# A change to a kernel

A Trainium2 kernel in raw Bass. Each change is traced through the code before it is run; then its result is given, and at the end why.

## The inputs

From the reference program:

~~~python
D_MODEL = 1024
BATCH = 1
SEQ = 512
DEPTH = 1
ATTN_HEADS = 8
ATTN_HEAD_DIM = 64
ATTN_V_DIM = 2 * ATTN_HEAD_DIM
ATTN_QBLOCK = 128
LAMBDA_BASE = 0.8
LAMBDA_SCALE = 0.6
LAMBDA_DECAY = 0.3
NUM_BUCKETS = 32
MAX_DISTANCE = 128
SSM_EXPAND = 2
D_INNER = SSM_EXPAND * D_MODEL
SSM_HEAD_DIM = 64
SSM_HEADS = D_INNER // SSM_HEAD_DIM
SSM_GROUPS = 8
SSM_HEADS_PER_GROUP = SSM_HEADS // SSM_GROUPS
D_STATE = 128
CONV_WIDTH = 4
SSM_CHUNK = 128
CONV_DIM = D_INNER + 2 * SSM_GROUPS * D_STATE
N_BRANCHES = 2
N_EXPERTS = 32
TOP_K = 4
D_EXPERT = D_MODEL
SWIGLU_LIMIT = 7.0
SWIGLU_ALPHA = 1.702
MOE_BLOCK = 128
RMS_EPS = 1e-6
SSM_EPS = 1e-5
Q_COLS = ATTN_HEADS * 2 * ATTN_HEAD_DIM
K_COLS = ATTN_HEADS * 2 * ATTN_HEAD_DIM
V_COLS = ATTN_HEADS * ATTN_V_DIM
Z_COLS = D_INNER
XBC_COLS = CONV_DIM
DT_COLS = SSM_HEADS
GATE_COLS = N_BRANCHES * D_MODEL
IN_COLS = Q_COLS + K_COLS + V_COLS + Z_COLS + XBC_COLS + DT_COLS + GATE_COLS
~~~

The reference program's inputs, by name, type and shape:

~~~text
x: float32 [1, 512, 1024]
g_mix: float32 [1, 1024]
w_in: float32 [1, 1024, 11296]
q_norm_g: float32 [1, 64]
k_norm_g: float32 [1, 64]
lambda_q1: float32 [1, 64]
lambda_k1: float32 [1, 64]
lambda_q2: float32 [1, 64]
lambda_k2: float32 [1, 64]
attn_sub_g: float32 [1, 128]
rel_bias: float32 [32, 8]
w_attn_o: float32 [1, 1024, 1024]
conv_w: float32 [1, 4, 4096]
conv_b: float32 [1, 4096]
dt_bias: float32 [1, 32]
a_log: float32 [1, 32]
d_skip: float32 [1, 32]
ssm_norm_g: float32 [1, 2048]
w_ssm_o: float32 [1, 2048, 1024]
w_out: float32 [1, 1024, 1024]
g_ffn: float32 [1, 1024]
w_router: float32 [1, 1024, 32]
b_router: float32 [1, 32]
w1: float32 [1, 32, 1024, 2048]
b1: float32 [1, 32, 2048]
w2: float32 [1, 32, 1024, 1024]
b2: float32 [1, 32, 1024]
~~~

## The kernel

This version passes the check below. Parts that the changes do not touch are left out, as marked.

~~~python
import math
from contextlib import ExitStack
import numpy as np
import concourse.bass as bass
from concourse import mybir
F32 = mybir.dt.float32
F32R = mybir.dt.float32r
I32 = mybir.dt.int32
U32 = mybir.dt.uint32
ALU = mybir.AluOpType
ACT = mybir.ActivationFunctionType
AX = mybir.AxisListType.X
P = 128
D = 1024
T = 512
KT = D // P
NT = T // P
HEADS = 8
HD = 64
HPG = 4
SSM_H = 32
GW = 256
# ... lines 23 to 27 left out
GRAW, GSPLIT = 2, 2
# ... lines 29 to 31 left out
def piece_count(i, m):
    return m + (3 if isinstance(i, int) and i == 0 and m < TILE_PIECES else 1)
def piece_ahead(i, m):
    if isinstance(i, int) and i == 0:
        return FIRST_PIECES[FIRST_PIECES.index(m) + GSPLIT]
    return m + GSPLIT
MIX_ORDER = (0, 1, 2, 4, 5, 6, 7, 3, 8, 9, 10, 11)
MIX_EARLY = 7
# ... lines 40 to 45 stand in the diff
NBIG = NSM = E // 2
NPAIR = NBIG - 1
# ... lines 48 to 54 left out
PLACE = {"S": [("S", n) if m == 1 else ("B", n) for m, n in STEP],
# ... lines 56 to 98 left out
class Signal:
    def __init__(self, sem, per_step=1, unit=1, base=0):
        self.sem, self.per_step, self.unit = sem, per_step, unit
        self.first = base + (1 if unit == 1 else 0)
    def at(self, step, k):
        assert k > 0 or self.first or not isinstance(step, int) or step > 0
        return step * (self.per_step * self.unit) + (k * self.unit + self.first)
def prime(eng, *signals):
    for s in signals:
        eng.sem_inc(s.sem, 1)
class Again:
    def __init__(self, sem, base):
        self.sem, self.base = sem, base
    def at(self, n):
        return self.base + n
class Chain:
    def __init__(self, sem, per_step=0):
        self.sem, self.per_step, self.base, self.n = sem, per_step, 0, 0
# ... lines 117 to 119 left out
    def link(self, ins):
        self.n += 1
        ins.then_inc(self.sem, 1)
        at = self.base + self.n
        self.eng.wait_ge(self.sem, at if self.step is None else self.step * self.per_step + at)
# ... lines 125 to 131 left out
        self.t, self.size, self.at = tensor, size, 0
    def reset(self, at=0):
        self.at = at
# ... lines 135 to 146 left out
def bcast_inner(ap, n):
    return ap.unsqueeze(2).to_broadcast([ap.shape[0], ap.shape[1], n])
def bcast_mid(ap, n):
    return ap.unsqueeze(1).to_broadcast([ap.shape[0], n, ap.shape[1]])
DVE_LINKS, ACT_LINKS = 32, 25
def decoder_layer(nc, x, small, consts, onehot_rows, gffn, rel_bias, par, w_mix, w_dt, w_tail, w_rt, w1, w2, b12,
                  tok_ids, pads, out):
    with ExitStack() as ctx:
        def sb(name, shape, dt=F32):
            return ctx.enter_context(nc.sbuf_tensor(name, shape, dt))
        def sem(name):
            return ctx.enter_context(nc.semaphore(name))
        def sig(name, per_step=1, unit=1):
            return Signal(sem(name), per_step, unit)
        h2_rows = nc.dram_tensor("h2_rows", (T, D), F32, kind="Internal").ap()
# ... lines 162 to 174 stand in the diff
        keep_base = nc.sbuf_base - 4 * 23552
        smalls = sb("smalls", [P, N_SMALL])
        cst = sb("cst", [P, N_CONST])
        eps = sb("eps", [P, 4])
# ... lines 179 to 185 left out
        ident, tri, after, ones, block_ones = cn("ident"), cn("tri"), cn("after"), cn("ones"), cn("block")
        loop_mem, keep_mem = Arena(big, 24576), Arena(keep, 23552)
# ... lines 188 to 202 left out
        aux = sb("aux", [P, 2048])
        aux_base = nc.sbuf_base - 4 * 2048
# ... lines 205 to 211 left out
        decay = ext_mem.take(HPG, P)
# ... lines 213 to 216 left out
        xd = ext_mem.take(GW)
        st = sb("st", [P, 32])
        yn = sb("yn", [P, GW])
        yn_of = (yn[:], sq[:, 1, 0:GW], sq[:, 1, GW:2 * GW], yn[:])
        at_diff = (slice(0, P), slice(P, 3 * P), slice(0, 3 * P), slice(0, T))
        biasT = sb("biasT", [P, GW])
        dT = loop_mem.take(NT, T)
        ez = loop_mem.take(GW)
# ... lines 225 to 244 stand in the diff
        dtv = sb("dtv", [P, NT, SSM_H])
        a_all = sb("a_all", [P, NT, SSM_H])
        eacum = sb("eacum", [P, NT, SSM_H])
        wend = sb("wend", [P, NT, SSM_H])
        eaend = sb("eaend", [P, NT, SSM_H])
        consts_in, x_in, wdt_in = sem("consts_in"), [sem(f"x_in{t}") for t in range(NT)], sem("wdt_in")
        ident_in, small_in, dist_in = sem("ident_in"), sem("small_in"), sem("dist_in")
# ... lines 252 to 260 stand in the diff
        bias_in = sig("bias_in", 1, 16)
        proj_done = sig("proj_done", 10)
# ... lines 263 to 268 left out
        sums_ready = sig("sums_ready", 2)
        root_ready = sig("root_ready", 2)
# ... lines 271 to 279 stand in the diff
        ydiag_ready, y_read, y_ready, yn_ready = (sig("ydiag_ready", 4), sig("y_read", 4), sig("y_ready", 4),
                                                  sig("yn_ready", 4))
        osq_ready, osum_ready, oroot_ready = sig("osq_ready"), sig("osum_ready"), sig("oroot_ready")
# ... lines 283 to 296 left out
        hot_ready, hot_used, table_ready, slots_ready = (sem("hot_ready"), sem("hot_used"), Again(dtp_ready, 1),
# ... lines 298 to 317 left out
        gidx_ready, sidx_ready, pickb_ready, picks_ready = (sig("gidx_ready"), sig("sidx_ready"), sig("pickb_ready"),
# ... lines 319 to 364 left out
        iota_i, mask, before, total = rt.take(NID).bitcast(I32), rt.take(NT, E), rt.take(NT, E), rt.take(E)
# ... lines 366 to 408 left out
        spare_used = [sig("spare_used0"), sig("spare_used1"),
# ... lines 410 to 412 left out
        ybidx_ready, ysidx_ready = (Signal(conv_ready.sem, base=HEADS * 4),
                                      Signal(silu_ready.sem, base=HEADS * 4))
        bias_ready = sem("bias_ready")
        x_rows = x.rearrange("a s d -> (a s) d")
        with nc.Block() as block:
# ... lines 418 to 426 left out
            def _(sp):
# ... lines 428 to 440 left out
                sp.dma_start(dT.rearrange("p a b -> p (a b)")[:, 0:KT * SSM_H], w_dt).then_inc(wdt_in, 16)
# ... lines 442 to 447 left out
                for n in range(2):
                    sp.dma_start(pick_rows[2 * E * n:2 * E * (n + 1)], consts[0:2 * E, o:o + w]).then_inc(pick_in, 16)
# ... lines 450 to 459 left out
                    load(p)
# ... lines 461 to 472 stand in the diff
                    sp.dma_start(biasT[:], bias_rows[bass.ds(i + 1, 1)].rearrange("a p n -> (a p) n")).then_inc(bias_in.sem, 16)
# ... lines 474 to 479 stand in the diff
                sp.wait_ge(ydiag_ready.sem, ydiag_ready.at(HEADS - 1, 4))
# ... lines 481 to 502 stand in the diff
                        pool.wait_ge(ydiag_ready.sem, ydiag_ready.at(i, u))
                        pool.wait_ge(y_read.sem, y_read.at(i, u))
                        xv = xb[:, u, 0:GW].rearrange("p (h c) -> p h c", h=HPG)
                        for dst, src in ((xdt, heads(dtv, u)), (xw, heads(wend, u))):
                            pool.tensor_tensor(dst.rearrange("p (h c) -> p h c", h=HPG), xv,
                                               bcast_inner(src, HD), ALU.mult)
                        dsk = SMALL["d_skip"][0]
# ... lines 510 to 519 stand in the diff
                prime(act, sigz_ready, phi_ready, ghi_ready, sigm_ready, mhi_ready, taps_ready, silu_ready, proj_read, root_ready, m0_read, decay_ready, exp_ready, yn_ready,
                      osq_ready, oroot_ready, xh_ready, ah_ready, sl_ready, yrow_ready, xsm_ready, sls_ready, as_ready,
# ... lines 522 to 526 left out
                def mean_square(t):
# ... lines 528 to 532 left out
                    act.activation(st[:, t:t + 1], st[:, t:t + 1], ACT.Exp, scale=-0.5).then_inc(rms_ready, 1)
                def high(t):
                    for half in range(2):
                        act.wait_ge(hT_read, 2 * t + half + 1)
                        r = (slice(None), slice(4 * half, 4 * half + 4), slice(t * P, (t + 1) * P))
                        act.activation(h_hi[r], hT[r], ACT.Copy).then_inc(hhi_ready, 1)
                def split(j, p):
                    act.wait_ge(piece_in[p % MRAW].sem, piece_in[p % MRAW].at(j, p // MRAW + 1))
                    apart(act, eps_ready)
                    if p >= 6:
                        act.wait_ge(proj_done.sem, proj_done.at(j, 0))
                        act.activation(vz_hi[:, (p - 6) * D:(p - 5) * D], mraw[:, p % MRAW], ACT.Copy).then_inc(
                            phi_ready.sem, 1)
                        return
                    if p >= 3:
                        act.wait_ge(proj_done.sem, proj_done.at(j, p - 2))
                    elif not isinstance(j, int) or j > 0:
                        act.wait_ge(proj_done.sem, proj_done.at(j - 1, p + 4))
                    act.activation(wm_hi[p % MSPLIT][:].rearrange("p a b -> p (a b)"), mraw[:, p % MRAW],
                                   ACT.Copy).then_inc(phi_ready.sem, 1)
                def tap(j, n):
                    act.wait_ge(proj_done.sem, proj_done.at(j, n + 1))
                    if n == 3:
                        act.wait_ge(ydiag_ready.sem, ydiag_ready.at(j, 0))
                    elif not isinstance(j, int):
                        act.wait_ge(m0_ready.sem, m0_ready.at(j - 1, 4))
                        if n == 2:
                            act.wait_ge(m1_ready.sem, m1_ready.at(j - 1, 7))
                    apart(act, eps_ready)
                    p0 = j * NPAR
                    act.activation(conv[:, n], proj_b[n % 2][:], ACT.Identity,
                                   scale=par_sb[:, bass.ds(p0 + (4 * n + 3), 1)],
                                   bias=par_sb[:, bass.ds(p0 + (16 + n), 1)]).then_inc(taps_ready.sem, 1)
# ... lines 566 to 578 left out
                act.activation(ez[:, 0:SSM_H], sm("a_log"), ACT.Exp).then_inc(lam_ready, 1)
# ... lines 580 to 584 left out
                act.wait_ge(dt_read, 1)
                ch.link(act.activation(eacum[:], wend[:], ACT.Exp, scale=-1.0))
                act.activation(eacum[:], eacum[:], ACT.Ln, bias=1.0).then_inc(dt_read, 1)
                act.wait_ge(dist_out, 16)
                tap(0, 1)
# ... lines 590 to 598 stand in the diff
                ch = act_loop
                def body(i, more):
# ... lines 601 to 604 left out
                    def squares(n):
                        act.wait_ge(proj_done.sem, proj_done.at(i, 5 + n))
                        act.wait_ge(scores_ready.sem, scores_ready.at(i, 0))
                        act.wait_ge(m1_read.sem, m1_read.at(i, 0))
                        ch.link(act.activation(qk[:, n], proj_b[n][:], ACT.Copy))
                        act.activation(sq[:, n], proj_b[n][:], ACT.Square).then_inc(proj_read.sem, 1)
                    def root(n):
                        act.wait_ge(sums_ready.sem, sums_ready.at(i, n + 1))
                        ch.link(act.activation(sq[:, n], s_b[n][:], ACT.Ln, bias=eps[:, 0:1], scale=1.0 / HD))
                        act.activation(sq[:, n], sq[:, n], ACT.Exp, scale=-0.5).then_inc(root_ready.sem, 1)
                    def take_vz(t):
                        act.wait_ge(proj_done.sem, proj_done.at(i, 7 + t))
                        if t:
                            act.wait_ge(z_ready.sem, z_ready.at(i, t))
                        else:
                            act.wait_ge(m1_ready.sem, m1_ready.at(i, 0))
                            act.wait_ge(y_ready.sem, y_ready.at(i, 0))
                        ch.link(act.activation(vz[:, t], proj_b[t % 2][:, 0:VZ], ACT.Copy))
                        act.activation(ez, proj_b[t % 2][:, P:VZ], ACT.Exp, scale=-1.0).then_inc(proj_read.sem, 1)
                        act.wait_ge(proj_read.sem, proj_read.at(i, 3 + t))
                        ch.link(act.activation(ez, ez, ACT.Ln, bias=1.0))
                        act.activation(ez, ez, ACT.Exp, scale=-1.0).then_inc(sigz_ready.sem, 1)
                    def take_xb(u):
                        act.wait_ge(m0_ready.sem, m0_ready.at(i, u + 1))
# ... lines 629 to 637 stand in the diff
                        act.wait_ge(max_ready.sem, max_ready.at(i, u + 1))
                        for m in range(2):
                            ins = act.activation(L[:, m, 0:n], L[:, m, 0:n], ACT.Exp, bias=st[:, 8 + m:9 + m],
                                                 accum_out=st[:, 10 + m:11 + m])
                        ins.then_inc(exp_ready.sem, 1)
                    def take_diff(us, k):
                        act.wait_ge(m0_ready.sem, m0_ready.at(i, k))
                        act.wait_ge(m1_ready.sem, m1_ready.at(i, 0))
# ... lines 646 to 649 left out
                    def norm_y(u, k):
                        act.wait_ge(y_ready.sem, y_ready.at(i, u + 1))
                        act.wait_ge(m0_ready.sem, m0_ready.at(i, k))
# ... lines 653 to 655 left out
                        act.activation(yn_of[u], ybuf, ACT.Copy, scale=st[:, 16:17]).then_inc(yn_ready.sem, 1)
                    def mix_high(a, b):
                        for n in MIX_ORDER[a:b]:
                            act.activation(mix_hi[:, 2 * n:2 * n + 2], mixT[:, 2 * n:2 * n + 2], ACT.Copy).then_inc(
                                mixhi_ready, 1)
                    def take_y(u, k):
                        act.wait_ge(m0_ready.sem, m0_ready.at(i, k))
# ... lines 663 to 712 left out
                    else:
                        take_y(0, 7)
                        act.wait_ge(graw_in[0].sem, graw_in[0].at(0, landed_raw(0, 2)))
                        act.wait_ge(proj_done.sem, proj_done.at(i, 10))
                        act.activation(g_hi[0][:].rearrange("p a b -> p (a b)"), first_raw, ACT.Copy).then_inc(
# ... lines 718 to 724 left out
                    act.wait_ge(m1_ready.sem, m1_ready.at(i, 8))
                    act.activation(sq[:, 0], m1_b[:], ACT.Square).then_inc(osq_ready.sem, 1)
# ... lines 727 to 730 left out
                    act.wait_ge(osum_ready.sem, osum_ready.at(i, 1))
                    ch.link(act.activation(sq[:, 1], s_b[0][:], ACT.Ln, bias=eps[:, 0:1], scale=1.0 / P))
                    act.activation(sq[:, 1], sq[:, 1], ACT.Exp, scale=-0.5).then_inc(oroot_ready.sem, 1)
# ... lines 734 to 738 left out
            def _(dve):
                prime(dve, plo_ready, glo_ready, mlo_ready, conv_ready, z_ready, qk_ready, m1_read, logits_ready, max_ready, diff_ready, cbm_ready,
                      mix_ready, y_read, y_ready, attn_out_read, ssm_out_read, merged_ready, xl_ready,
                      al_ready, u_ready, act_ready, us_ready, acts_ready)
                dve.sem_inc(glo_ready.sem, len(GATES))
                ch = dve_step
                ch.start(dve)
                dve.memset(eps[:, 0:1], RMS_EPS)
                dve.memset(eps[:, 1:2], SSM_EPS).then_inc(eps_ready, 1)
                def scale_x(t):
                    dve.wait_ge(rms_ready, t + 1)
                    xt = xin[:, t * D:(t + 1) * D]
                    dve.tensor_scalar(xt, xt, st[:, t:t + 1], None, ALU.mult).then_inc(h_ready, 1)
                def take_hT(t):
                    for half in range(2):
# ... lines 754 to 757 left out
                        dve.tensor_tensor(hT[:, 4 * half:4 * half + 4, t * P:(t + 1) * P],
                                          hT_bank(b)[:].rearrange("p (a b) -> p a b", a=4),
                                          bcast_inner(smalls[:, 4 * half:4 * half + 4], P), ALU.mult).then_inc(hT_read, 1)
                def low(t):
                    r = (slice(None), slice(None), slice(t * P, (t + 1) * P))
                    dve.wait_ge(hhi_ready, 2 * (t + 1))
                    dve.tensor_tensor(h_lo[r], hT[r], h_hi[r].bitcast(F32), ALU.subtract).then_inc(hlo_ready, 1)
                def split(j, p):
# ... lines 766 to 771 left out
                    dve.tensor_tensor(lo, mraw[:, p % MRAW], hi.bitcast(F32), ALU.subtract).then_inc(plo_ready.sem, 1)
# ... lines 773 to 794 left out
                dve.wait_ge(dtp_ready, 1)
                dve.tensor_copy(diff, m0_b[:]).then_inc(dtp_read, 1)
# ... lines 797 to 814 left out
                dproj = m1_b[:, 0:NT * SSM_H].rearrange("p (c h) -> p c h", c=NT)
                ch.link(dve.tensor_tensor(dtv[:], dproj, bcast_mid(sm("dt_bias"), NT), ALU.add))
                ch.link(dve.tensor_scalar(a_all[:], dtv[:], -1.0, None, ALU.mult))
                ch.link(dve.tensor_scalar(eaend[:], dtv[:], 0.0, None, ALU.max))
                dve.tensor_tensor(wend[:], dtv[:], a_all[:], ALU.max).then_inc(dt_read, 1)
                dve.wait_ge(dt_read, 2)
# ... lines 821 to 831 stand in the diff
                dve.tensor_tensor(wend[:], wend[:], dtv[:], ALU.mult).then_inc(decays_ready, 1)
# ... lines 833 to 836 left out
                def body(i, more):
# ... lines 838 to 845 left out
                    def masked_cb(u):
                        dve.wait_ge(m1_ready.sem, m1_ready.at(i, 2 * u + 1))
                        dve.wait_ge(mix_ready.sem, mix_ready.at(i, u))
                        dve.tensor_tensor(cbm, m1_b[:, 0:P], tri, ALU.mult).then_inc(m1_read.sem, 1)
                    def logits(u):
# ... lines 851 to 853 left out
                        dve.wait_ge(scores_ready.sem, scores_ready.at(i, u + 1))
# ... lines 855 to 866 left out
                    def make_mix(u):
                        dve.wait_ge(decay_ready.sem, decay_ready.at(i, u + 1))
                        dve.wait_ge(m1_read.sem, m1_read.at(i, 2 * u + 1))
                        dve.wait_ge(ydiag_ready.sem, ydiag_ready.at(i, u))
                        dve.tensor_tensor(mix, decay, bcast_mid(cbm, HPG), ALU.mult).then_inc(mix_ready.sem, 1)
                    def make_diff(u, k):
                        n, to = (u + 1) * P, diff[:, at_diff[u]]
                        dve.wait_ge(exp_ready.sem, exp_ready.at(i, u + 1))
                        dve.wait_ge(m0_ready.sem, m0_ready.at(i, k))
# ... lines 876 to 878 left out
                        dve.scalar_tensor_tensor(out=to, in0=L[:, 1, 0:n], scalar=st[:, 13:14],
                                                 in1=to, op0=ALU.mult, op1=ALU.add).then_inc(
# ... lines 881 to 956 left out
                    else:
                        dve.wait_ge(ghi_ready.sem, ghi_ready.at(0, piece_count(0, 2)))
                        dve.tensor_tensor(g_lo[0][:].rearrange("p a b -> p (a b)"), first_raw,
                                          g_hi[0][:].rearrange("p a b -> p (a b)").bitcast(F32),
                                          ALU.subtract).then_inc(glo_ready.sem, 1)
                        for n, p in enumerate(MIX_ORDER[0:MIX_EARLY]):
                            rows_ = (slice(None), slice(2 * p, 2 * p + 2))
                            dve.wait_ge(mixhi_ready, n + 1)
                            dve.tensor_tensor(mix_lo[rows_], mixT[rows_], mix_hi[rows_].bitcast(F32),
                                              ALU.subtract).then_inc(mixlo_ready, 1)
                    dve.wait_ge(oroot_ready.sem, oroot_ready.at(i, 1))
                    dve.scalar_tensor_tensor(out=attnT[:, bass.ds(i, 1), :].rearrange("p a b -> p (a b)"),
                                             in0=m1_b[:], scalar=sm("subg"), in1=sq[:, 1], op0=ALU.mult,
# ... lines 970 to 973 left out
                        assert ch.n == ch.per_step, ("links per step", ch.n)
# ... lines 975 to 981 stand in the diff
                for b in range(2 * NT):
# ... lines 983 to 986 left out
                    for k in range(4):
                        c = t * D + (4 * half + k) * P
                        ins = pe.transpose(hT_bank(b)[:, k * P:(k + 1) * P], xin[:, c:c + P], ident)
# ... lines 990 to 996 left out
                def project_dt():
# ... lines 998 to 1004 left out
                    ins.then_inc(dtp_ready, 1)
                def sum_dt():
                    pe.wait_ge(pick_in, 32)
                    pe.wait_ge(dtp_read, 1)
                    for t in range(NT):
                        ins = pe.matmul(m1_b[:, t * SSM_H:(t + 1) * SSM_H], diff[:, t * P:(t + 1) * P], pick_rows[:],
                                        start=True, stop=True)
# ... lines 1012 to 1020 stand in the diff
                            pe.wait_ge(proj_read.sem, proj_read.at(j, 0) - 1)
                    elif use < 2:
                        pe.wait_ge(proj_read.sem, proj_read.at(j, 0))
                    elif use < 6:
                        pe.wait_ge(conv_ready.sem, conv_ready.at(j, use - 1))
                    else:
                        pe.wait_ge(proj_read.sem, proj_read.at(j, use - 5))
                def project(j, n, k0=0, k1=KT):
                    if k0 == 0:
# ... lines 1030 to 1036 stand in the diff
                                            stop=(k == KT - 1 and w is lo))
                    if k1 == KT:
                        ins.then_inc(proj_done.sem, 1)
                project_dt()
                pe.wait_ge(hlo_ready, NT)
                project(0, 0)
                sum_dt()
                project(0, 1)
                pe.wait_ge(a_ready, 1)
                pe.wait_ge(consts_in, 64)
                av = a_all[:].rearrange("p c h -> p (c h)")
# ... lines 1048 to 1057 stand in the diff
                        pe.wait_ge(plo_ready.sem, plo_ready.at(i, PIECES))
                        hi, lo = (w[:].rearrange("p (a b) -> p a b", a=KT) for w in (vz_hi, vz_lo))
                        for k in range(KT):
                            for h, w in ((h_hi, hi), (h_hi, lo), (h_lo, hi)):
                                ins = pe.matmul(proj_b[t % 2][:, 0:VZ], h[:, k, t * P:(t + 1) * P], w[:, k],
                                                start=(k == 0 and h is h_hi and w is hi),
                                                stop=(k == KT - 1 and h is h_lo))
                        ins.then_inc(proj_done.sem, 1)
                    def turn_xb(u):
# ... lines 1067 to 1069 left out
                        for n in range(3):
                            ins = pe.transpose(m0_b[:, n * P:(n + 1) * P], conv[:, n, u * P:(u + 1) * P], ident)
                        ins.then_inc(m0_ready.sem, 1)
                    def sum_squares(n):
                        pe.wait_ge(proj_read.sem, proj_read.at(i, n + 1))
                        if n == 0:
# ... lines 1076 to 1086 stand in the diff
                            pe.wait_ge(qk_ready.sem, qk_ready.at(i, 2))
                            pe.wait_ge(root_ready.sem, root_ready.at(i, 2))
# ... lines 1089 to 1093 left out
                        ins.then_inc(scores_ready.sem, 1)
                    def cb(u):
# ... lines 1096 to 1099 left out
                        pe.matmul(m1_b[:, 0:P], conv[:, 2, c], conv[:, 3, c], start=True, stop=True).then_inc(
                            m1_ready.sem, 1)
                    def y_and_state(u):
                        pe.wait_ge(y_read.sem, y_read.at(i, u))
                        pe.wait_ge(mix_ready.sem, mix_ready.at(i, u + 1))
                        pe.wait_ge(xs_ready.sem, xs_ready.at(i, u + 1))
# ... lines 1106 to 1112 left out
                        ins.then_inc(ydiag_ready.sem, 1)
                        if u < NT - 1:
                            pe.wait_ge(m1_read.sem, m1_read.at(i, 2 * u + 1))
                            pe.matmul(m1_b[:, P:P + GW], xb[:, u, 2 * P:3 * P], xw, start=True, stop=True).then_inc(
                                m1_ready.sem, 1)
                    def turn_diff(u, n, k):
                        pe.wait_ge(diff_ready.sem, diff_ready.at(i, u + 1))
                        pe.wait_ge(m0_read.sem, m0_read.at(i, k))
                        for j in range(n):
                            ins = pe.transpose(m0_b[:, j * P:(j + 1) * P], diff[:, j * P:(j + 1) * P], ident)
                        ins.then_inc(m0_ready.sem, 1)
                    def turn_y(u, k):
                        pe.wait_ge(yn_ready.sem, yn_ready.at(i, u + 2))
                        pe.wait_ge(m0_read.sem, m0_read.at(i, k))
                        for v in range(2):
                            for j in range(2):
# ... lines 1129 to 1135 stand in the diff
                    project(i, 5)
                    turn_xb(1)
# ... lines 1138 to 1144 stand in the diff
                    cb(1)
# ... lines 1146 to 1158 stand in the diff
                    cb(3)
                    turn_diff(2, 3, 5)
                    scores(3)
                    project(i + 1, 1)
                    turn_y(0, 6)
                    y_and_state(3)
                    project(i + 1, 2, 0, KT // 2)
# ... lines 1166 to 1173 left out
                    ins.then_inc(m1_ready.sem, 1)
# ... lines 1175 to 1179 left out
                    pe.matmul(s_b[0][:], ones, sq[:, 0], start=True, stop=True).then_inc(osum_ready.sem, 1)
# ... lines 1181 to 1225 left out
            def _(sp):
# ... lines 1227 to 1281 left out
                def freed(j, kind, p):
# ... lines 1283 to 1296 left out
                    of, i = PLACE[before[0]][before[1]]
                    if before[0] == "B" and isinstance(n, int) and n == NPAIR:
                        of, i = "S", KT + before[1]
# ... lines 1300 to 1362 left out
            def _(pe):
# ... lines 1364 to 1441 left out
                def positions(t):
                    pe.wait_ge(mask_ready, t + 1)
                    to = bank[6][:, (NT + t) * E:(NT + t + 1) * E]
# ... lines 1445 to 1566 left out
                def unit(j, kind, p):
                    m, n = STEP[p]
                    of, i = PLACE[kind][p]
# ... lines 1570 to 1678 left out
            def _(act):
                def split(i, m):
                    act.wait_ge(proj_done.sem, proj_done.at(HEADS, len(GATES)))
                    act.wait_ge(graw_in[m % GRAW].sem, graw_in[m % GRAW].at(i, landed_raw(i, m)))
                    act.activation(g_hi[m % GSPLIT][:].rearrange("p a b -> p (a b)"), graw[:, m % GRAW],
                                   ACT.Copy).then_inc(ghi_ready.sem, 1)
                def split_out(k, used):
                    of, landed_, n = wout_raw(k)
                    act.wait_ge(gpiece_used.sem, gpiece_used.at(0, used))
                    act.wait_ge(landed_.sem, n)
                    act.activation(wout_hi[k][:], of, ACT.Copy).then_inc(ghi_ready.sem, 1)
                def ahead(i, m):
# ... lines 1691 to 1696 left out
                    act.activation(g_hi[n % GSPLIT][:].rearrange("p a b -> p (a b)"), graw[:, n % GRAW],
                                   ACT.Copy).then_inc(ghi_ready.sem, 1)
                def split_mix(a, b):
                    for n in MIX_ORDER[a:b]:
                        act.activation(mix_hi[:, 2 * n:2 * n + 2], mixT[:, 2 * n:2 * n + 2], ACT.Copy).then_inc(
# ... lines 1702 to 1708 left out
                def body(i):
                    for j in range(2):
                        m = j * TILE_PIECES
                        for g in range(2):
# ... lines 1713 to 1719 stand in the diff
                                act.wait_ge(gpiece_used.sem, gpiece_used.at(i, m + g + 1))
                                act.activation(sg[:, g], bank[g][:], ACT.Sigmoid).then_inc(sigm_ready.sem, 1)
                                ahead(i, m + g)
                        for n in (3, 4) if isinstance(i, int) and i == j == 0 else (2, 3, 4):
                            ahead(i, m + n)
                        if isinstance(i, int) and i == KT // 2 - 1 and j == 1:
# ... lines 1726 to 1730 left out
                        act.activation(merged_hi[r].rearrange("p a b -> p (a b)"),
                                       mergedT[r].rearrange("p a b -> p (a b)"), ACT.Copy).then_inc(mhi_ready.sem, 1)
# ... lines 1733 to 1742 left out
                for t in range(NT):
# ... lines 1744 to 1747 left out
                    act.activation(ms, ms, ACT.Exp, scale=-0.5).then_inc(rstd_ready.sem, 1)
# ... lines 1749 to 1751 left out
                    act.activation(h2, h2, ACT.Copy, scale=ms).then_inc(h2_ready.sem, 1)
                    act.wait_ge(h2_ready.sem, h2_ready.at(t + 1))
                    act.dma_start(h2_rows[t * P:(t + 1) * P, :], h2).then_inc(h2_out[t % 2], 16)
                    if t == 1:
                        act.wait_ge(bias_scaled, 4)
                        for r in (0, 2 * E):
                            act.activation(bias_hl[r:r + E, :], b12_raw[r:r + E, :], ACT.Copy).then_inc(bias_hi_ready, 1)
                ch.end()
                def split_at(u, s, r, count):
# ... lines 1761 to 1763 left out
                    act.activation(w_hi[:, s], raw[r], ACT.Copy).then_inc(hi_ready, 1)
                def split(j, kind, p):
                    of, i = PLACE[kind][p]
# ... lines 1767 to 1858 left out
            def _(dve):
                def split(i, m):
# ... lines 1861 to 1866 left out
                    of = wout_raw(m)[0] if isinstance(i, int) and i == KT // 2 else graw[:, m % GRAW]
# ... lines 1868 to 2018 left out
                def split(j, kind, p):
                    of, i = PLACE[kind][p]
                    assert of == "B"
                    split_at(b_unit(j, i), (KT + i) % SPLIT, slot_of(j, kind, p))
                def low(b, hi, lo, ready, done):
# ... lines 2024 to 2340 left out
    return bass.AP(tensor=rows.tensor, offset=rows.offset + (P - 1), ap=[[GL, HEADS], [-1, P], [1, 2 * P]])
# ... lines 2342 to 2366 left out
def lay_out(i):
# ... lines 2368 to 2371 left out
    parts = {"g_mix": cols(i["g_mix"]), "qg": np.tile(i["q_norm_g"][0], 2)[:, None],
# ... lines 2373 to 2421 left out
~~~

## The check

Each version is built for the chip and then run in the instruction-level simulator with its race detector on. The run must end, and the outputs must be finite and agree with the reference within bounds. A version can fail by a data race, a semaphore race, a deadlock, NaN or inf, wrong values, a read of memory that it has not written, or a refusal by the build. The simulator fills memory that was never written with NaN and refuses most reads of bytes that still belong to an earlier tile.

## Change 1, to the kernel above

~~~diff
--- before.py
+++ after.py
@@ -40,6 +40,7 @@
 def landed_raw(i, m):
     return m // GRAW + (2 if isinstance(i, int) and i == 0 and m < TILE_PIECES else 1)
 NPAR = 22
+SEG_AFTER = (2, 3, 5, 6)
 E = 32
 TOPK = 4
 CAP, CS = 128, 64
@@ -162,13 +163,15 @@
         dist_rows = nc.dram_tensor("dist_rows", (HEADS, GL), F32, kind="Internal").ap()
         bias_rows = nc.dram_tensor("bias_rows", (HEADS, P, 2 * P), F32, kind="Internal").ap()
         y_tok = nc.dram_tensor("y_tok", (T * TOPK, D), F32, kind="Internal").ap()
+        acum_rows = nc.dram_tensor("acum_rows", (NT * SSM_H, P), F32, kind="Internal").ap()
+        acum_steps = acum_rows.rearrange("(c i h) l -> c i (h l)", c=NT, i=HEADS)
         y_blocks = y_tok.rearrange("(b r) n -> b r n", b=HEADS)
         y_half = y_tok.rearrange("r (h n) -> (r h) n", h=2)
         h2_half = h2_rows.rearrange("r (h n) -> (r h) n", h=2)
         bank = [ctx.enter_context(nc.psum_tensor(f"bank{b}", [P, 512], F32)) for b in range(8)]
         proj_b = bank[0:2]
         s_b = bank[2:4]
-        m0_b, m1_b, seg_b, y_b = bank[4:8]
+        m0_b, m1_b, spare_b, y_b = bank[4:8]
         big = sb("big", [P, 24576])
         big_base = nc.sbuf_base - 4 * 24576
         keep = sb("keep", [P, 23552])
@@ -225,20 +228,15 @@
         ybuf = loop_mem.take(GW)
         ytmp = loop_mem.take(GW)
         cbm = loop_mem.take(P)
-        dT_at = loop_mem.at - P - 3 * GW - NT * T
         def parts(name, shape, base, at):
             return nc.alloc_sbuf_tensor_at(name, shape, F32R, offset=base + 4 * at)
         h_hi, h_lo = parts("h_hi", [P, KT, T], big_base, 0), parts("h_lo", [P, KT, T], big_base, KT * T)
         vz_hi = parts("vz_hi", [P, KT * VZ], keep_base, 12288)
         vz_lo = parts("vz_lo", [P, KT * VZ], keep_base, 12288 + KT * VZ)
         spots = ((keep_base, 18432), (big_base, loop_mem.at), (big_base, loop_mem.at + 2 * D))
-        after_r = parts("after_r", [P, P], big_base, loop_mem.at + 4 * D)
+        acum_t = big[:, loop_mem.at + 4 * D:loop_mem.at + 4 * D + P]
         assert loop_mem.at + 4 * D + P <= 24576
-        am_hi = parts("am_hi", [P, HPG, P], aux_base, 3 * T)
-        dT_low = parts("dT_low", [P, NT, T], big_base, dT_at)
-        am_lo = dT_low[:, 2:4, 0:2 * P]
-        aa_hi = dT_low[:, 1, 0:P].rearrange("p (c h) -> p c h", c=NT)
-        aa_lo = dT_low[:, 3, 2 * P:3 * P].rearrange("p (c h) -> p c h", c=NT)
+        seg_of = (aux[:, 3 * T:4 * T].rearrange("p (k n) -> p k n", k=2), dT[:, 2:4, 0:2 * P])
         wm_hi = [parts(f"wm_hi{n}", [P, KT, P], base, at) for n, (base, at) in enumerate(spots)]
         wm_lo = [parts(f"wm_lo{n}", [P, KT, P], base, at + D) for n, (base, at) in enumerate(spots)]
         xin = keep[:, 12288:16384]
@@ -252,9 +250,11 @@
         rms_ready, eps_ready = sem("rms_ready"), sem("eps_ready")
         h_ready, hT_banks, hT_read = sem("h_ready"), sem("hT_banks"), sem("hT_read")
         hhi_ready, hlo_ready = sem("hhi_ready"), sem("hlo_ready")
-        after_ready, pick_in, dtp_ready, dtp_read = sem("after_ready"), sem("pick_in"), sem("dtp_ready"), sem("dtp_read")
+        pick_in, dtp_ready, dtp_read = sem("pick_in"), sem("dtp_ready"), sem("dtp_read")
+        rows_in = [Signal(sem("rows_in0"), NT // 2, 16, 16), sig("rows_in1", NT // 2, 16)]
         dt_ready, dt_read, a_ready, cums_ready, decays_ready = (
             sem("dt_ready"), sem("dt_read"), sem("a_ready"), sem("cums_ready"), sem("decays_ready"))
+        acum_ready, acum_out = Again(dt_read, 2), rows_in[0]
         dist_ready, dist_read, dist_out, lam_ready = sem("dist_ready"), sem("dist_read"), sem("dist_out"), sem("lam_ready")
         piece_in = [sig(f"piece_in{n}", PIECES // MRAW, 16) for n in range(MRAW)]
         phi_ready, plo_ready = sig("phi_ready", PIECES), sig("plo_ready", PIECES)
@@ -271,9 +271,8 @@
         qk_ready = sig("qk_ready", 2)
         m0_ready, m0_read = sig("m0_ready", 9), sig("m0_read", 9)
         m1_ready, m1_read = sig("m1_ready", 8), sig("m1_read", 8)
-        am_ready = sig("am_ready", 4)
         xs_ready = sig("xs_ready", 4)
-        seg_ready, decay_ready = sig("seg_ready", 4), sig("decay_ready", 4)
+        seg_ready, decay_ready = sig("seg_ready", 8), sig("decay_ready", 4)
         scores_ready, logits_ready = sig("scores_ready", 4), sig("logits_ready", 4)
         max_ready, exp_ready, diff_ready = sig("max_ready", 4), sig("exp_ready", 4), sig("diff_ready", 4)
         cbm_ready, mix_ready = sig("cbm_ready", 4), sig("mix_ready", 4)
@@ -461,12 +460,22 @@
                 sp.wait_ge(dist_out, 32)
                 sp.dma_start(biasT[:], bias_rows[0]).then_inc(bias_in.sem, 16)
                 load(7)
+                def load_acum(i, u):
+                    sp.dma_start(seg_of[u % 2], acum_steps[u, bass.ds(i, 1)].to_broadcast([P, HPG * P]).rearrange(
+                        "p (k n) -> p k n", k=2)).then_inc(rows_in[u % 2].sem, 16)
+                sp.wait_ge(acum_out.sem, acum_out.at(0, 0))
+                load_acum(0, 0)
+                load_acum(0, 1)
                 load(8)
                 with sp.Fori(0, HEADS - 1) as i:
                     for p in range(PIECES):
                         sp.wait_ge(plo_ready.sem, plo_ready.at(i + 1, p - MRAW + 1))
                         sp.dma_start(mraw[:, p % MRAW], w_mix[bass.ds(i + 1, 1), piece_of(p)].rearrange(
                             "a p n -> (a p) n")).then_inc(piece_in[p % MRAW].sem, 16)
+                        if p in SEG_AFTER:
+                            u = SEG_AFTER.index(p)
+                            sp.wait_ge(decay_ready.sem, decay_ready.at(i, u + 1))
+                            load_acum(i + u // 2, (u + 2) % NT)
                     sp.dma_start(y_blocks[bass.ds(i, 1)].rearrange("a r n -> (a r) n"), x_rows[0:2 * P, :]).then_inc(
                         y_filled, 16)
                     sp.wait_ge(logits_ready.sem, logits_ready.at(i, 4))
@@ -474,6 +483,10 @@
                 for p, m in enumerate(GATES):
                     sp.wait_ge(plo_ready.sem, plo_ready.at(HEADS, p - MRAW + 1))
                     sp.dma_start(mraw[:, p % MRAW], w_tail[m]).then_inc(piece_in[p % MRAW].sem, 16)
+                    if p in SEG_AFTER[:2]:
+                        u = SEG_AFTER.index(p)
+                        sp.wait_ge(decay_ready.sem, decay_ready.at(HEADS - 1, u + 1))
+                        load_acum(HEADS - 1, u + 2)
                 sp.dma_start(y_blocks[HEADS - 1], x_rows[0:2 * P, :]).then_inc(y_filled, 16)
                 sp.wait_ge(proj_done.sem, proj_done.at(HEADS - 1, 10))
                 sp.dma_start(first_raw, w_tail[2]).then_inc(graw_in[0].sem, 16)
@@ -481,22 +494,21 @@
                 sp.dma_start(graw[:, 1], w_tail[3]).then_inc(graw_in[1].sem, 16)
             @block.gpsimd
             def _(pool):
-                prime(pool, am_ready, xs_ready, gidx_ready, sidx_ready, pickb_ready, picks_ready, *spare_used[0:2])
+                prime(pool, seg_ready, xs_ready, gidx_ready, sidx_ready, pickb_ready, picks_ready, *spare_used[0:2])
                 pool.wait_ge(decays_ready, 3)
-                pool.wait_ge(after_ready, 1)
                 with pool.Fori(0, HEADS) as i:
                     h4 = i * HPG
                     def heads(table, u):
                         return table[:, u, bass.ds(h4, HPG)]
-                    def make_am(u):
-                        pool.wait_ge(seg_ready.sem, seg_ready.at(i, u))
-                        pool.tensor_tensor(am_hi[:], bcast_mid(tri, HPG), bcast_inner(heads(aa_hi, u).bitcast(F32), P),
-                                           ALU.mult)
-                        low = heads(aa_lo, u).bitcast(F32).rearrange("p (k h) -> p k h", k=2)
-                        pool.tensor_tensor(am_lo.rearrange("p k (h c) -> p k h c", h=2),
-                                           tri.unsqueeze(1).unsqueeze(1).to_broadcast([P, 2, 2, P]),
-                                           low.unsqueeze(3).to_broadcast([P, 2, 2, P]),
-                                           ALU.mult).then_inc(am_ready.sem, 1)
+                    def make_seg(u):
+                        pool.wait_ge(rows_in[u % 2].sem, rows_in[u % 2].at(i, u // 2 + 1))
+                        of = seg_of[u % 2].rearrange("p k (h c) -> p k h c", h=2)
+                        at = heads(a_all, u).rearrange("p (k h) -> p k h", k=2)
+                        pool.tensor_tensor(of, of, at.unsqueeze(3).to_broadcast([P, 2, 2, P]), ALU.subtract).then_inc(
+                            seg_ready.sem, 1)
+                        pool.wait_ge(seg_ready.sem, seg_ready.at(i, 2 * u + 1))
+                        pool.tensor_tensor(of, of, tri.unsqueeze(1).unsqueeze(1).to_broadcast([P, 2, 2, P]), ALU.mult).then_inc(
+                            seg_ready.sem, 1)
                     def make_xs(u):
                         pool.wait_ge(m0_read.sem, m0_read.at(i, u + 1))
                         pool.wait_ge(m1_ready.sem, m1_ready.at(i, min(2 * u, 6)))
@@ -510,10 +522,10 @@
                         pool.tensor_tensor(xd.rearrange("p (h c) -> p h c", h=HPG), xv,
                                            bcast_inner(smalls[:, bass.ds(h4 + dsk, HPG)], HD),
                                            ALU.mult).then_inc(xs_ready.sem, 1)
-                    make_am(0)
+                    make_seg(0)
                     for u in range(NT):
                         if u < NT - 1:
-                            make_am(u + 1)
+                            make_seg(u + 1)
                         make_xs(u)
             @block.scalar
             def _(act):
@@ -590,9 +602,14 @@
                 split(0, 4)
                 act.wait_ge(cums_ready, 1)
                 cum = y_b[:, 0:384].rearrange("p (k c h) -> p k c h", k=3, c=NT)
+                act.activation(a_all[:], cum[:, 0], ACT.Copy).then_inc(acum_ready.sem, 1)
                 act.activation(eacum[:], cum[:, 0], ACT.Exp).then_inc(decays_ready, 1)
                 act.activation(wend[:], cum[:, 1], ACT.Exp)
                 act.activation(eaend[:], cum[:, 2], ACT.Exp).then_inc(decays_ready, 1)
+                act.wait_ge(acum_ready.sem, acum_ready.at(2))
+                act.activation(acum_t, spare_b[:, 0:P], ACT.Copy).then_inc(acum_ready.sem, 1)
+                act.wait_ge(acum_ready.sem, acum_ready.at(3))
+                act.dma_start(acum_rows, acum_t).then_inc(acum_out.sem, 16)
                 tap(0, 2)
                 split(0, 5)
                 ch.end()
@@ -629,9 +646,9 @@
                         act.wait_ge(xs_ready.sem, xs_ready.at(i, 0))
                         act.activation(xb[:, u], m0_b[:, 0:3 * P], ACT.Copy).then_inc(m0_read.sem, 1)
                     def make_decay(u):
-                        act.wait_ge(seg_ready.sem, seg_ready.at(i, u + 1))
+                        act.wait_ge(seg_ready.sem, seg_ready.at(i, 2 * u + 2))
                         act.wait_ge(mix_ready.sem, mix_ready.at(i, u))
-                        act.activation(decay.rearrange("p a b -> p (a b)"), seg_b[:], ACT.Exp).then_inc(
+                        act.activation(decay.rearrange("p (k h) c -> p k (h c)", k=2), seg_of[u % 2], ACT.Exp).then_inc(
                             decay_ready.sem, 1)
                     def softmax_exp(u):
                         n = (u + 1) * P
@@ -821,11 +838,7 @@
                 ch.link(dve.tensor_tensor(dtv[:], eaend[:], eacum[:], ALU.add))
                 ch.link(dve.tensor_tensor(a_all[:], dtv[:], bcast_mid(ez[:, 0:SSM_H], NT), ALU.mult))
                 dve.tensor_scalar(a_all[:], a_all[:], -1.0, None, ALU.mult).then_inc(a_ready, 1)
-                dve.wait_ge(a_ready, 1)
-                ch.link(dve.tensor_copy(aa_hi, a_all[:]))
-                dve.tensor_tensor(aa_lo, a_all[:], aa_hi.bitcast(F32), ALU.subtract).then_inc(after_ready, 1)
                 dve.wait_ge(consts_in, 64)
-                dve.tensor_copy(after_r[:], after).then_inc(after_ready, 1)
                 taps(0, 1)
                 split(0, 4)
                 dve.wait_ge(decays_ready, 2)
@@ -975,7 +988,7 @@
                 steps_of_mixer(dve, body)
             @block.tensor
             def _(pe):
-                prime(pe, proj_done, sums_ready, m0_ready, m1_ready, seg_ready, scores_ready, ydiag_ready, osum_ready,
+                prime(pe, proj_done, sums_ready, m0_ready, m1_ready, scores_ready, ydiag_ready, osum_ready,
                       gpiece_used, tx_ready, ta_ready, txs_ready, tas_ready)
                 pe.sem_inc(gpiece_used.sem, len(GATES))
                 pe.wait_ge(ident_in, 16)
@@ -1012,9 +1025,7 @@
                     ins.then_inc(dt_ready, 1)
                 def free_proj(j, use):
                     if isinstance(j, int) and j == HEADS and use >= 2:
-                        if use == 2:
-                            pe.wait_ge(decay_ready.sem, decay_ready.at(HEADS - 1, 4))
-                        else:
+                        if use == 3:
                             pe.wait_ge(y_read.sem, y_read.at(HEADS - 1, 4))
                     elif use == 0:
                         if not isinstance(j, int) or j > 0:
@@ -1030,7 +1041,7 @@
                         free_proj(j, n)
                         pe.wait_ge(plo_ready.sem, plo_ready.at(j, n + 1))
                     hi, lo = wm_hi[n % MSPLIT], wm_lo[n % MSPLIT]
-                    to = (*proj_b, seg_b, y_b)[n] if isinstance(j, int) and j == HEADS else proj_b[n % 2]
+                    to = (*proj_b, spare_b, y_b)[n] if isinstance(j, int) and j == HEADS else proj_b[n % 2]
                     for k in range(k0, k1):
                         for w, h in ((hi, h_hi), (hi, h_lo), (lo, h_hi)):
                             ins = pe.matmul(to[:], w[:, k], h[:, k], start=(k == 0 and w is hi and h is h_hi),
@@ -1048,10 +1059,12 @@
                 for n, m in enumerate((tri, after, ones)):
                     ins = pe.matmul(y_b[:, n * P:(n + 1) * P], m, av, start=True, stop=True)
                 ins.then_inc(cums_ready, 1)
-                project(0, 2)
+                project(0, 2, 0, KT // 4)
+                pe.wait_ge(acum_ready.sem, acum_ready.at(1))
+                pe.transpose(spare_b[:, 0:P], av, ident).then_inc(acum_ready.sem, 1)
+                project(0, 2, KT // 4, KT)
                 project(0, 3)
                 pe.wait_ge(decays_ready, 3)
-                pe.wait_ge(after_ready, 2)
                 def body(i, more):
                     def project_vz(t):
                         free_proj(i, 6 + t)
@@ -1076,11 +1089,6 @@
                             pe.wait_ge(oroot_ready.sem, oroot_ready.at(i, 0))
                             pe.wait_ge(logits_ready.sem, logits_ready.at(i, 0))
                         pe.matmul(s_b[n][:], block_ones, sq[:, n], start=True, stop=True).then_inc(sums_ready.sem, 1)
-                    def seg(u):
-                        pe.wait_ge(am_ready.sem, am_ready.at(i, u + 1))
-                        pe.wait_ge(decay_ready.sem, decay_ready.at(i, u))
-                        pe.matmul(seg_b[:], after_r[:], am_hi[:].rearrange("p a b -> p (a b)"), start=True, stop=False)
-                        pe.matmul(seg_b[:], after_r[:], am_lo, start=False, stop=True).then_inc(seg_ready.sem, 1)
                     def scores(u):
                         n = (u + 1) * P
                         if u == 0:
@@ -1129,7 +1137,6 @@
                                 ins = pe.transpose(m0_b[:, (2 * j + v) * P:(2 * j + v + 1) * P],
                                                    yn_of[u + v][:, j * P:(j + 1) * P], ident)
                         ins.then_inc(m0_ready.sem, 1)
-                    seg(0)
                     project(i, 4)
                     turn_xb(0)
                     cb(0)
@@ -1138,7 +1145,6 @@
                     sum_squares(0)
                     y_and_state(0)
                     turn_xb(2)
-                    seg(1)
                     project_vz(0)
                     sum_squares(1)
                     turn_xb(3)
@@ -1146,13 +1152,11 @@
                     project_vz(1)
                     scores(0)
                     y_and_state(1)
-                    seg(2)
                     project_vz(2)
                     scores(1)
                     cb(2)
                     project_vz(3)
                     scores(2)
-                    seg(3)
                     y_and_state(2)
                     turn_diff(1, 3, 4)
                     project(i + 1, 0)
@@ -1713,7 +1717,7 @@
                             act.wait_ge(attn_out_read.sem if g == 0 else ssm_out_read.sem,
                                         (attn_out_read if g == 0 else ssm_out_read).at(i, j))
                             if isinstance(i, int) and i == 0:
-                                of = (seg_b, y_b)[g] if j == 0 else bank[g]
+                                of = (spare_b, y_b)[g] if j == 0 else bank[g]
                                 act.wait_ge(proj_done.sem, proj_done.at(HEADS, GATES.index(m + g) + 1))
                                 act.activation(sg[:, g], of[:], ACT.Sigmoid).then_inc(sigm_ready.sem, 1)
                             else:
~~~

### Trace

1. Diff, in order.
 - `SEG_AFTER = (2, 3, 5, 6)` added.
 - DRAM `acum_rows` [128,128] and view `acum_steps` [4,8,512] added; bank 6 renamed `spare_b`.
 - `after_r`, `am_hi`, `am_lo`, `aa_hi`, `aa_lo` go; `acum_t` takes the bytes of `after_r`; `seg_of` takes `aux[:, 3T:4T]` and `dT[:, 2:4, 0:256]`.
 - Semaphores: `after_ready`, `am_ready` out; `rows_in0`, `rows_in1` in; `acum_ready` reuses `dt_read`; `seg_ready` goes to 8 per step.
 - SP: `load_acum` in prologue, loop and tail. Pool: `make_am` becomes `make_seg`. ACT: copy into `a_all`, copy to `acum_t`, DMA out; `make_decay` reads SBUF.
 - DVE: three splitting ops and a wait go. PE: `seg` goes, one transpose is added inside `project(0, 2)`, `free_proj` loses a wait.

2. Arithmetic. The old product gave, at partition m and column l, the sum of a[k] for m<k<=l. `cum[:, 0]` is `tri` against `av`, an inclusive prefix sum. The new value is (acum[l] - acum[m]) * tri[m,l]: the same for l>=m and 0 for l<m. `make_mix` still multiplies by `cbm`, masked by `tri`. The unmasked difference is finite, so times 0 is 0. Equal values.

3. Layout. `av` has columns (c h), so the transpose gives row c*32+h. The view `"(c i h) l -> c i (h l)"` gives h=4, row c*32+4i+h. Pool takes `table[:, u, bass.ds(h4, HPG)]` with h4=4i, the same heads. Source [1,512] is broadcast to [128,512] and split to [128,2,256]; both destinations are [128,2,256]. Only dim 0 walks partitions. Matches.

4. `a_all` is overwritten. Does a reader still need a? The cums matmuls read `av`, and ACT writes after `act.wait_ge(cums_ready, 1)`. The DVE readers are removed. The transpose waits `acum_ready.at(1)`. Pool first waits `decays_ready` 3, whose ACT increments follow the copy in ACT's FIFO, and also `rows_in`, which descends from ACT's wait at 5. Ordered.

5. `dt_read` values. DVE makes 1, ACT makes 2 (`eacum` Ln). Copy 3; PE waits 2+1=3, transpose makes 4; ACT waits 4, copy makes 5; ACT waits 5, DMA. One increment is possible at a time. Whether another hidden `Again` uses `dt_read` is not printed.

6. `rows_in`. For slot 0, base 16 and unit 16 give first=16. `acum_out.at(0,0)`=16, met by the ACT DMA's full 16. Load (0,0) gives 32; Pool waits `at(0,1)`=32; load (0,2) gives 48=`at(0,2)`; step 1 u=0 waits 64. Slot 1 gives 16, 32, 48. Step 7, slot 0: 256 and 272. Can two DMAs share a semaphore in flight? Each reload waits `decay_ready.at(i, u+1)`, which requires Pool to have seen the previous count. No. The assert in `at` holds for `acum_out`, since first is 16.

7. Load indices. Loop i=0: p=2 loads (0,2), p=3 (0,3), p=5 (1,0), p=6 (1,1). i=6 ends with (7,0),(7,1). The tail at p=2,3 loads (7,2),(7,3). All 32 are loaded once, in range.

8. `seg_ready`. Pool primes 1, PE's prime is dropped. Step i, u: the first op gives 8i+2u+2, equal to `at(i,2u+1)`; the second gives 8i+2u+3, equal to `at(i,2u+2)`, which ACT awaits. The Pool read-after-write has its own wait. The slot's rewrite waits for ACT's exp through `decay_ready`. Closed both ways.

9. First write into `seg_of`. The old `am_hi` and `am_lo` were the same bytes, first written after `decays_ready` 3. Could the earlier DMA hit something live? `w_dt` lies in `dT[:, 0, 0:256]`, disjoint. `acum_out` follows the PE transpose, `dt_read`, and the cums. Hidden owners of `aux` in the prologue are not printed. During steps the bytes were already reserved for the old operands. No printed conflict.

10. `acum_t`: `loop_mem.at + 4D`, past the last weight spot (2D+2D); it was `after_r`. ACT writes it, waits, then DMA reads it. Closed.

11. Bank 6. The transpose falls between the k=1 and k=2 products of `project(0, 2)`, which accumulates in bank 0. The Trainium skill's PSUM page says clearing reaches only the written bank, so the open group survives. Earlier bank-6 contents would be `hT_bank` data, read before `hlo_ready` NT, which PE awaited. Before `project(HEADS, 2)` the ACT read is covered by many later ACT signals. The `use == 3` wait for bank 7 stays.

12. Prologue deadlock? PE reaches `project(0,2,0,2)` needing `conv_ready.at(0,1)` and three split pieces; DVE passes those before waiting `decays_ready` 2. ACT's `split(0,4)` needs `proj_done.at(0,2)`, done by `project(0,1)`. ACT's new wait needs only the transpose; `tap(0,2)` follows. SP blocks between `load(7)` and `load(8)`; ACT's chain needs neither. Closed.

13. Loop deadlock? Pool runs `make_seg(2)` before `make_xs(1)`. Load (i,2) needs `plo_ready.at(i+1,0)`, all pieces of step i, which `project_vz(0)` needs anyway, before `y_and_state(1)`. Load (i,3) needs `split(i+1,0)`, gated on `proj_done.at(i,4)`, already true early; `make_xs(2)` then feeds `y_and_state(2)`. PE issues `project(i+1,0)` soon afterwards. p=6 needs `split(i+1,3)`, behind `project(i+1,0)`, and decay(i,4); that split serves the end of step i. The order of splits and `make_decay` in the ACT and DVE bodies is left out, so this cannot be fully shown.

14. Removed PE waits: `decay_ready` protected bank 6 only, `am_ready` the old operands, `after_ready` the rounded matrix. Pool's `tri` is covered because DVE waits `consts_in` 64 before the third `decays_ready`. DVE's removed link is in the prologue; the per-step count is untouched.

15. Legality. Pool touches SBUF only, with three free dims as before. The fp32 transpose into fp32 PSUM is fine. ACT's DMA reads SBUF. Semaphore total is unchanged: two out, two in.

16. Weighing: no printed line shows a fault. The riskiest new access is SP's reload of `seg_of[u % 2]`, closed by `sp.wait_ge(decay_ready.sem, decay_ready.at(i, u + 1))`. The residual risk is a cycle through SP's queue via the unseen ACT and DVE order, then a hidden prologue use of those bytes. A pass is forecast.

Verdict before the run: it passes the check (chance of passing: 77 in 100).

### Result

The version passed the check. It also gave the right result on a Trainium2 chip.

## Why change 1 passed

A near version was refused by the build:

~~~text
AssertionError: tensor_tensor on nc.gpsimd: min with in0 dt.float32, in1 dt.float32 and out dt.float32 has no Pool-engine datapath: with a floating-point out the Pool engine runs only pow, or add, subtract and mult on floating-point inputs (neuron-cc: NCC_IBIR766 "the Pool engine only supports pow/add/subtract/mult for float TensorTensor", or NCC_IXCG966 / NCC_IXCG083 when in0 is a 32- or 64-bit integer); use nc.vector.tensor_tensor
  line 2424, in kernel: decoder_layer(nc, *args)
  line 495, in decoder_layer: @block.gpsimd
  line 525, in _: make_seg(0)
  line 510, in make_seg: pool.tensor_tensor(seg_of[u % 2], seg_of[u % 2], eps[:, 3:4].unsqueeze(2).to_broadcast([P, 2, 2 * P]),
~~~

From that version to this one:

~~~diff
--- before.py
+++ after.py
@@ -508,6 +508,6 @@
                             seg_ready.sem, 1)
                         pool.wait_ge(seg_ready.sem, seg_ready.at(i, 2 * u + 1))
-                        pool.tensor_tensor(seg_of[u % 2], seg_of[u % 2], eps[:, 3:4].unsqueeze(2).to_broadcast([P, 2, 2 * P]),
-                                           ALU.min).then_inc(seg_ready.sem, 1)
+                        pool.tensor_tensor(of, of, tri.unsqueeze(1).unsqueeze(1).to_broadcast([P, 2, 2, P]), ALU.mult).then_inc(
+                            seg_ready.sem, 1)
                     def make_xs(u):
                         pool.wait_ge(m0_read.sem, m0_read.at(i, u + 1))
@@ -761,5 +761,4 @@
                 ch = dve_step
                 ch.start(dve)
-                dve.memset(eps[:, 3:4], 0.0)
                 dve.memset(eps[:, 0:1], RMS_EPS)
                 dve.memset(eps[:, 1:2], SSM_EPS).then_inc(eps_ready, 1)
~~~

The new Pool code must keep the exponent harmless where l is below m. There `acum[l] - acum[m]` is a sum of negated negative steps, so it is positive, and `ACT.Exp` of it could overflow. Inf times the zero in `cbm` would be NaN; that is not run. The second op, `pool.tensor_tensor(of, of, tri...to_broadcast([P, 2, 2, P]), ALU.mult)`, sets those entries to 0 before `make_decay`. Exp then gives 1, and the triangular mask in `cbm` removes it. On and above the diagonal the value is unchanged.

The near version bounded the same entries with `ALU.min` against zeros in `eps[:, 3:4]`. The build refused it: with a floating-point out, the Pool engine runs only pow, or add, subtract and mult on floating-point inputs. The rule that decides the near case comes from that message. Subtract and mult are both on its list, and `tri` needs no extra memset.

The in-place pair is ordered by `pool.wait_ge(seg_ready.sem, seg_ready.at(i, 2 * u + 1))`. The GPSIMD page's warning that consecutive Pool instructions are no barrier concerns partitions that a different core wrote; here both instructions cover the same 128 partitions, so each core reads back its own, and the wait orders the pair in any case. ACT reads after `seg_ready.at(i, 2 * u + 2)`, and SP reloads the slot only after `decay_ready.at(i, u + 1)`.

The trace in hindsight. The forecast was right. Steps 6 to 8 decided the ordering: the `rows_in[0]` values 16, 32, 48, 64, then 256 and 272, the 2 + 28 + 2 = 32 loads, and the `seg_ready` values 8i+2u+2 and 8i+2u+3 all recount. Step 2 reached the zero below the diagonal but did not name the possible overflow of the exponential. Step 15 checked Pool's memory and dimensions, not whether its ALU operations are allowed, which is where the near version failed. Step 9 (owners of `aux`), step 11 (`hT_bank` contents), step 12 (earlier DVE splits and taps) and step 13 (the value of `MRAW`, split order) rested partly on left-out lines. The pass settles their doubts about deadlock and overlap for this version, and the chip run gave the right result.

To carry over. When a `tensor_tensor` with a floating-point out moves to the Pool engine, check its ALU operation against add, subtract, mult and pow. When a masked difference feeds an exponential, check that the unwanted half is bounded before the exponential, not only masked after it.
